# A change to a kernel

A Trainium2 kernel in Tile. Each change is traced through the code before it is run; then its result is given, and at the end why.

## The inputs

From the reference program:

~~~python
D_MODEL = 1024
BATCH = 1
SEQ = 512
DEPTH = 2
N_A = DEPTH // 2
N_B = DEPTH - N_A
D_FF = 2816
LRU_WIDTH = D_MODEL
LRU_BLOCKS = 4
LRU_BW = LRU_WIDTH // LRU_BLOCKS
CONV_W = 4
LRU_C = 8.0
N_HEADS = 16
HEAD_DIM = 64
D_ATTN = N_HEADS * HEAD_DIM
Q_BLOCK = 128
EPS = 1e-6
kernel_name = "yoco_rglru_stickbreaking_macaron"
_drawn_inputs = setup_inputs
def setup_inputs(seed: int = 0) -> dict:
    key = jax.random.key(seed)
    keys = jax.random.split(key, 32)
    counter = [0]
    f32 = jnp.float32
    def nk():
        k = keys[counter[0]]
        counter[0] += 1
        return k
    def w(shape, fan_in, scale=1.0):
        return jax.random.normal(nk(), shape, f32) * (scale * fan_in ** -0.5)
    def gain(shape):
        return 1.0 + 0.02 * jax.random.normal(nk(), shape, f32)
    def bias(shape):
        return 0.02 * jax.random.normal(nk(), shape, f32)
    a0 = jax.random.uniform(nk(), (N_A, LRU_WIDTH), f32, 0.9, 0.999)
    return {
        "x": jax.random.normal(nk(), (BATCH, SEQ, D_MODEL), f32),
        "ffn1_norm": gain((DEPTH, D_MODEL)),
        "ffn1_w13": w((DEPTH, D_MODEL, 2 * D_FF), D_MODEL),
        "ffn1_w2": w((DEPTH, D_FF, D_MODEL), D_FF, 0.5),
        "mix_norm": gain((DEPTH, D_MODEL)),
        "a_w_in": w((N_A, D_MODEL, 2 * LRU_WIDTH), D_MODEL),
        "a_conv_w": w((N_A, CONV_W, LRU_WIDTH), CONV_W),
        "a_conv_b": bias((N_A, LRU_WIDTH)),
        "a_w_r": w((N_A, LRU_BLOCKS, LRU_BW, LRU_BW), LRU_BW),
        "a_b_r": bias((N_A, LRU_WIDTH)),
        "a_w_i": w((N_A, LRU_BLOCKS, LRU_BW, LRU_BW), LRU_BW),
        "a_b_i": bias((N_A, LRU_WIDTH)),
        "a_lambda": jnp.log(a0) - jnp.log1p(-a0),
        "a_w_out": w((N_A, LRU_WIDTH, D_MODEL), LRU_WIDTH),
        "kv_norm": gain((D_MODEL,)),
        "w_kv": w((D_MODEL, 2 * D_ATTN), D_MODEL),
        "k_norm": gain((HEAD_DIM,)),
        "b_w_q": w((N_B, D_MODEL, D_ATTN), D_MODEL),
        "q_norm": gain((N_B, HEAD_DIM)),
        "b_w_o": w((N_B, D_ATTN, D_MODEL), D_ATTN),
        "ffn2_norm": gain((DEPTH, D_MODEL)),
        "ffn2_w13": w((DEPTH, D_MODEL, 2 * D_FF), D_MODEL),
        "ffn2_w2": w((DEPTH, D_FF, D_MODEL), D_FF, 0.5),
    }
def setup_inputs(seed=0):
    import zlib
    import numpy as np
    out = dict(_drawn_inputs(seed))
    spreads = {}
    factors = {'ffn1_norm': 8.0,
     'mix_norm': 4.568,
     'a_b_r': 8.0,
     'a_b_i': 8.0,
     'kv_norm': 14.266,
     'k_norm': 8.0,
     'q_norm': 23.911,
     'ffn2_norm': 8.0,
     'a_conv_b': 2.9}
    for name, (base, spread) in spreads.items():
        noise = np.random.default_rng([zlib.crc32(name.encode()), seed]).standard_normal(out[name].shape)
        drawn = base * np.exp(spread * noise) if base else spread * noise
        out[name] = __import__('jax').numpy.asarray(drawn.astype(out[name].dtype))
    for name, factor in factors.items():
        out[name] = (out[name] * factor).astype(out[name].dtype)
    return out
~~~

## The kernel

This version passes the check below.

~~~python
from contextlib import ExitStack
import concourse.bass as bass
import concourse.tile as tile
from concourse import mybir
from concourse._compat import with_exitstack
F32 = mybir.dt.float32
F32R = mybir.dt.float32r
AF = mybir.ActivationFunctionType
ALU = mybir.AluOpType
P = 128
S = 512
D = 1024
KT = D // P
DFF = 2816
FT = DFF // P
THIRDS = ((0, 8), (8, 16), (16, 22))
NH = 16
HD = 64
NPAIR = NH // 2
NCH = S // P
NBLK = 4
EPS = 1e-6
LRU_C = 8.0
G_FFN1, G_MIX, G_FFN2, G_KV = (0, 32), (8, 40), (16, 48), 24
C_CONVW, C_CONVB, C_BR, C_BI, C_LAM, C_KG, C_QG, NPRM = 56, 88, 96, 104, 112, 120, 121, 122
class Weights:
    def __init__(self, nc, pool, plan, ahead):
        self.nc, self.pool, self.plan, self.ahead = nc, pool, plan, ahead
        self.ready, self.at = [], 0
    def _emit(self, j):
        key, src, cols, hi_eng, lo_eng = self.plan[j]
        nc = self.nc
        raw = self.pool.tile([P, 1024], F32, tag="w_raw", name=f"wr{j}")
        hi = self.pool.tile([P, 1024], F32R, tag="w_hi", name=f"wh{j}")
        lo = self.pool.tile([P, 1024], F32R, tag="w_lo", name=f"wl{j}")
        nc.sync.dma_start(raw[:, :cols], src)
        if hi_eng == "act":
            nc.scalar.copy(out=hi[:, :cols], in_=raw[:, :cols])
        else:
            nc.gpsimd.tensor_scalar(out=hi[:, :cols], in0=raw[:, :cols], scalar1=1.0, scalar2=0.0, op0=ALU.mult, op1=ALU.add)
        eng = nc.vector if lo_eng == "dve" else nc.gpsimd
        eng.tensor_tensor(out=lo[:, :cols], in0=raw[:, :cols], in1=hi[:, :cols].bitcast(F32), op=ALU.subtract)
        self.ready.append((key, hi, lo))
    def get(self, key):
        while len(self.ready) < min(len(self.plan), self.at + 1 + self.ahead):
            self._emit(len(self.ready))
        k, hi, lo = self.ready[self.at]
        assert k == key, (k, key)
        self.ready[self.at] = None
        self.at += 1
        return hi, lo
@with_exitstack
def trunk(ctx, tc, a, out):
    nc = tc.nc
    PSUM, DRAM = bass.MemoryType.PSUM, bass.MemoryType.DRAM
    cp = ctx.enter_context(tc.tile_pool(name="cp", bufs=1))
    xp = ctx.enter_context(tc.tile_pool(name="xp", bufs=8))
    hp = ctx.enter_context(tc.tile_pool(name="hp", bufs=8))
    wp = ctx.enter_context(tc.tile_pool(name="wp", bufs=3))
    tp = ctx.enter_context(tc.tile_pool(name="tp", bufs=2))
    pp = ctx.enter_context(tc.tile_pool(name="pp", bufs=8, space=PSUM))
    dp = ctx.enter_context(tc.tile_pool(name="dp", bufs=8, space=DRAM))
    def psum(name):
        return pp.tile([P, S], F32, tag="ps", name=name)
    def temp(tag, name, dt=F32, bufs=2, shape=None):
        return tp.tile(shape or [P, S], dt, tag=tag, name=name, bufs=bufs)
    def mm(o, l, r, start, stop):
        nc.tensor.matmul(o, l, r, start=start, stop=stop, skip_group_check=True)
    prm = cp.tile([P, NPRM], F32, name="prm")
    nc.scalar.dma_start(prm, a["prm"])
    epsc = cp.tile([P, 1], F32, name="epsc")
    nc.vector.memset(epsc, EPS)
    onesf = cp.tile([P, P], F32, name="onesf")
    nc.vector.memset(onesf, 1.0)
    cf = cp.tile([P, P], F32, name="cf")
    def sel(name, cmp, sign, val):
        t = cp.tile([P, P], F32R, name=name)
        nc.gpsimd.affine_select(out=cf, in_=onesf, compare_op=cmp, fill=0.0, base=0, pattern=[[-sign, P]], channel_multiplier=sign)
        nc.vector.tensor_scalar(out=t, in0=cf, scalar1=val, scalar2=None, op0=ALU.mult)
        return t
    ntri = sel("ntri", ALU.is_ge, 1, -1.0)
    ident = sel("ident", ALU.is_equal, 1, 1.0)
    nones = cp.tile([P, P], F32R, name="nones")
    nc.vector.tensor_scalar(out=nones, in0=onesf, scalar1=-1.0, scalar2=None, op0=ALU.mult)
    blk = cp.tile([P, P], F32, name="blk")
    nc.vector.memset(blk, 0.0)
    nc.vector.memset(blk[0:HD, 0:HD], 1.0)
    nc.vector.memset(blk[HD:P, HD:P], 1.0)
    mask2 = cp.tile([P, 2, P], F32R, name="mask2")
    mask0 = cp.tile([P, 2, P], F32R, name="mask0")
    nc.vector.memset(cf, 0.0)
    nc.gpsimd.affine_select(out=cf, in_=cf, compare_op=ALU.is_gt, fill=-1e30, base=0, pattern=[[1, P]], channel_multiplier=-1)
    nc.vector.tensor_copy(mask2[:, 0], cf)
    nc.vector.tensor_copy(mask2[:, 1], cf)
    nc.vector.tensor_copy(mask0[:, 0], cf)
    nc.vector.memset(mask0[:, 1].bitcast(F32), 0.0)
    def small(name):
        return cp.tile([P, KT], F32, name=name)
    lam = prm[:, C_LAM:C_LAM + KT]
    c4, cm8, le, ls, lq, lt = (small(n) for n in ("c4", "cm8", "le", "ls", "lq", "lt"))
    nc.scalar.activation(out=le, in_=lam, func=AF.Abs)
    nc.scalar.activation(out=le, in_=le, func=AF.Exp, scale=-1.0)
    nc.vector.tensor_scalar(out=lt, in0=le, scalar1=2.0, scalar2=None, op0=ALU.add)
    nc.vector.reciprocal(out=lt, in_=lt)
    nc.vector.tensor_tensor(out=ls, in0=le, in1=lt, op=ALU.mult)
    nc.vector.tensor_tensor(out=lq, in0=ls, in1=ls, op=ALU.mult)
    nc.vector.tensor_scalar(out=lt, in0=lq, scalar1=1.0 / 15, scalar2=1.0 / 13, op0=ALU.mult, op1=ALU.add)
    for n in (11, 9, 7, 5, 3, 1):
        nc.vector.tensor_tensor(out=lt, in0=lt, in1=lq, op=ALU.mult)
        nc.vector.tensor_scalar(out=lt, in0=lt, scalar1=1.0 / n, scalar2=None, op0=ALU.add)
    nc.vector.tensor_tensor(out=lt, in0=lt, in1=ls, op=ALU.mult)
    nc.vector.tensor_scalar(out=ls, in0=lam, scalar1=-1.0, scalar2=0.0, op0=ALU.mult, op1=ALU.max)
    nc.vector.scalar_tensor_tensor(out=lt, in0=lt, scalar=2.0, in1=ls, op0=ALU.mult, op1=ALU.add)
    nc.vector.tensor_scalar(out=c4, in0=lt, scalar1=LRU_C / 2, scalar2=None, op0=ALU.mult)
    nc.vector.tensor_scalar(out=cm8, in0=lt, scalar1=-LRU_C, scalar2=None, op0=ALU.mult)
    kg, qg = cp.tile([P, 1], F32, name="kg"), cp.tile([P, 1], F32, name="qg")
    nc.vector.tensor_scalar(out=kg, in0=prm[:, C_KG:C_KG + 1], scalar1=-1.0 / (2 * HD), scalar2=None, op0=ALU.mult)
    nc.vector.tensor_scalar(out=qg, in0=prm[:, C_QG:C_QG + 1], scalar1=-1.0 / (2 * HD * HD ** 0.5), scalar2=None, op0=ALU.mult)
    plan = []
    def plan_w(key, src, hi="act", lo="dve", cols=1024):
        plan.append((key, src, cols, hi, lo))
    def plan_ffn(n, l):
        for lo, hi in THIRDS:
            for i in range(lo, hi):
                plan_w((n, l, "g", i), a[f"{n}_w13"][l, i])
                plan_w((n, l, "u", i), a[f"{n}_w13"][l, FT + i])
            for m in range(KT):
                plan_w((n, l, "d", lo, m), a[f"{n}_w2"][l, m, :, lo * P:hi * P], cols=(hi - lo) * P)
    plan_ffn("ffn1", 0)
    for m in range(KT):
        plan_w(("rec", m), a["w_in"][KT + m])
        if m % 2 == 1 and m > 1:
            plan_w(("ri", m // 2 - 1), a["w_ri"][m // 2 - 1])
    plan_w(("gate", 0), a["w_in"][0])
    plan_w(("ri", NBLK - 1), a["w_ri"][NBLK - 1])
    for m in range(1, KT):
        plan_w(("gate", m), a["w_in"][m])
    for m in range(KT):
        plan_w(("wout", m), a["w_out"][m])
    plan_ffn("ffn2", 0)
    for p in range(NPAIR):
        plan_w(("k", p), a["w_k"][p])
    for g in range(2):
        for c in range(4):
            plan_w(("v", g, c), a["w_v"][g, c])
    plan_ffn("ffn1", 1)
    for p in range(NPAIR):
        plan_w(("q", p), a["w_q"][p])
    for m in range(KT):
        plan_w(("wo", m), a["w_o"][m])
    plan_ffn("ffn2", 1)
    W = Weights(nc, wp, plan, 2)
    def gain(idx, kt):
        return prm[:, idx + kt:idx + kt + 1]
    def steps(ps, wt, ht, n=KT):
        hi, lo = wt
        todo = []
        for j in range(n):
            ws = slice(j * P, (j + 1) * P)
            xh, xl = ht[j]
            todo += [(hi[:, ws], xh, j == 0, False), (hi[:, ws], xl, False, False), (lo[:, ws], xh, False, j == n - 1)]
        return [lambda t=t: mm(ps, *t) for t in todo]
    def product(ps, wt, ht, n=KT):
        for f in steps(ps, wt, ht, n):
            f()
    def product2(pa, wa, pb, wb, ht, n=KT):
        fa, fb = steps(pa, wa, ht, n), steps(pb, wb, ht, n)
        c = 3 * (n - 1)
        for f in fa[:c] + fb[:c] + fa[c:] + fb[c:]:
            f()
    class Norm:
        def __init__(self, name):
            self.name, self.acc = name, None
        def add(self, m, xt, dests):
            sq = temp("sq", f"sq_{self.name}{m}")
            nc.scalar.activation(out=sq, in_=xt, func=AF.Square)
            if m == 0:
                self.acc = temp("acc", f"acc_{self.name}", bufs=1)
                nc.vector.tensor_copy(self.acc, sq)
            else:
                nc.vector.tensor_tensor(out=self.acc, in0=self.acc, in1=sq, op=ALU.add)
            for g, tag, lst in dests:
                lst.append(split_gain(xt, gain(g, m), tag, f"{self.name}{tag}{m}"))
        def rstd(self):
            ps = psum(f"ss_{self.name}")
            nc.tensor.matmul(ps, onesf, self.acc, start=True, stop=True)
            y = temp("rs", f"rs_{self.name}", bufs=2)
            t = temp("sq", f"rt_{self.name}")
            nc.scalar.preload_act_table_set("natural_log_exp_and_others")
            nc.scalar.activation(out=y, in_=ps, func=AF.Ln, scale=1.0 / D, bias=epsc)
            nc.scalar.activation(out=y, in_=y, func=AF.Exp, scale=-0.5)
            nc.scalar.activation(out=t, in_=y, func=AF.Square)
            nc.vector.scalar_tensor_tensor(out=t, in0=ps, scalar=D * EPS, in1=t, op0=ALU.add, op1=ALU.mult)
            nc.vector.scalar_tensor_tensor(out=y, in0=t, scalar=-3.0 * D, in1=y, op0=ALU.add, op1=ALU.mult)
            nc.vector.tensor_scalar(out=y, in0=y, scalar1=-0.5 / D, scalar2=None, op0=ALU.mult)
            return y
    def split_gain(xt, g, tag, name):
        hi = hp.tile([P, S], F32R, tag=tag + "h", name=name + "h")
        lo = hp.tile([P, S], F32R, tag=tag + "l", name=name + "l")
        nc.scalar.activation(out=hi, in_=xt, func=AF.Identity, scale=g)
        nc.vector.scalar_tensor_tensor(out=lo, in0=xt, scalar=g, in1=hi.bitcast(F32), op0=ALU.mult, op1=ALU.subtract)
        return hi, lo
    def split(xt, tag, name):
        hi = hp.tile([P, S], F32R, tag=tag + "h", name=name + "h")
        lo = hp.tile([P, S], F32R, tag=tag + "l", name=name + "l")
        nc.scalar.copy(out=hi, in_=xt)
        nc.vector.tensor_tensor(out=lo, in0=xt, in1=hi.bitcast(F32), op=ALU.subtract)
        return hi, lo
    def ffn(n, l, ht, rs, after):
        r = None
        for lo_t, hi_t in THIRDS:
            act = []
            for i in range(lo_t, hi_t):
                pg, pu = psum(f"pg{n}{l}{i}"), psum(f"pu{n}{l}{i}")
                wg = W.get((n, l, "g", i))
                if i == lo_t:
                    product2(pg, wg, pu, W.get((n, l, "u", i)), ht)
                else:
                    product(pg, wg, ht)
                    product(pu, W.get((n, l, "u", i)), ht)
                if r is None:
                    r = rs()
                tg, tu = temp("t0", f"tg{n}{l}{i}"), temp("t1", f"tu{n}{l}{i}")
                nc.vector.tensor_tensor(out=tg, in0=pg, in1=r, op=ALU.mult)
                nc.scalar.activation(out=tg, in_=tg, func=AF.Silu)
                nc.vector.tensor_tensor(out=tu, in0=pu, in1=r, op=ALU.mult)
                nc.vector.tensor_tensor(out=tu, in0=tu, in1=tg, op=ALU.mult)
                act.append(split(tu, "c", f"a{n}{l}{i}"))
            for m in range(KT):
                pd = psum(f"pd{n}{l}{lo_t}{m}")
                product(pd, W.get((n, l, "d", lo_t, m)), act, hi_t - lo_t)
                nc.vector.scalar_tensor_tensor(out=x[m], in0=pd, scalar=0.5, in1=x[m], op0=ALU.mult, op1=ALU.add)
                if hi_t == FT:
                    after(m, x[m])
    x = [xp.tile([P, S], F32, tag="x", name=f"x{m}") for m in range(KT)]
    n0 = Norm("n0")
    h = []
    for m in range(KT):
        (nc.scalar if m % 2 else nc.sync).dma_start(x[m], a["x"][:, m])
    for m in range(KT):
        n0.add(m, x[m], [(G_FFN1[0], "a", h)])
    n1, h1 = Norm("n1"), []
    ffn("ffn1", 0, h, n0.rstd, lambda m, t: n1.add(m, t, [(G_MIX[0], "a", h1)]))
    r1 = None
    xc, xcs, hs = {}, {}, {}
    def recurrent(m):
        nonlocal r1
        ps = psum(f"rec{m}")
        product(ps, W.get(("rec", m)), h1)
        if r1 is None:
            r1 = n1.rstd()
        rec = temp("rec", f"rect{m}", shape=[P, S + 3])
        nc.gpsimd.memset(rec[:, 0:3], 0.0)
        nc.vector.tensor_tensor(out=rec[:, 3:], in0=ps, in1=r1, op=ALU.mult)
        xc[m] = hp.tile([P, S], F32, tag="bh", name=f"xc{m}")
        nc.scalar.activation(out=xc[m], in_=rec[:, 3:], func=AF.Identity, scale=gain(C_CONVW + 3 * KT, m), bias=gain(C_CONVB, m))
        for k in range(3):
            nc.vector.scalar_tensor_tensor(out=xc[m], in0=rec[:, k:k + S], scalar=gain(C_CONVW + k * KT, m), in1=xc[m], op0=ALU.mult, op1=ALU.add)
        xcs[m] = split(xc[m], "c", f"xc{m}")
    def gates(b):
        hi, lo = W.get(("ri", b))
        wv = [t.rearrange("p (g k c) -> p g k c", g=2, k=2) for t in (hi, lo)]
        ri = {}
        for m in (2 * b, 2 * b + 1):
            for g in range(2):
                ps = psum(f"ri{m}{g}")
                ms = slice((m % 2) * P, (m % 2) * P + P)
                for k in range(2):
                    xh, xl = xcs[2 * b + k]
                    mm(ps, wv[0][:, g, k, ms], xh, k == 0, False)
                    mm(ps, wv[0][:, g, k, ms], xl, False, False)
                    mm(ps, wv[1][:, g, k, ms], xh, False, k == 1)
                t = temp("g", f"g{g}_{m}", bufs=8)
                nc.scalar.activation(out=t, in_=ps, func=AF.Sigmoid, bias=gain((C_BR, C_BI)[g], m))
                ri[m, g] = t
        for m in (2 * b, 2 * b + 1):
            r, i = ri[m, 0], ri[m, 1]
            a0 = temp("t2", f"a0_{m}")
            s = temp("t3", f"s_{m}")
            nc.scalar.activation(out=a0, in_=r, func=AF.Exp, scale=cm8[:, m:m + 1])
            nc.scalar.activation(out=r, in_=r, func=AF.Tanh, scale=c4[:, m:m + 1])
            nc.vector.tensor_scalar(out=a0, in0=a0, scalar1=1.0, scalar2=None, op0=ALU.add)
            nc.vector.scalar_tensor_tensor(out=s, in0=r, scalar=1.0, in1=a0, op0=ALU.add, op1=ALU.mult)
            nc.vector.scalar_tensor_tensor(out=s, in0=s, scalar=-4.0, in1=a0, op0=ALU.add, op1=ALU.mult)
            nc.gpsimd.tensor_scalar(out=a0, in0=s, scalar1=-0.5, scalar2=-1.0, op0=ALU.mult, op1=ALU.add)
            nc.gpsimd.tensor_tensor(out=i, in0=i, in1=xc[m], op=ALU.mult)
            ri[m] = (r, i, a0, s)
        for m in (2 * b, 2 * b + 1):
            r, i, a0, s = ri[m]
            nc.scalar.activation(out=r, in_=r, func=AF.Sqrt)
            nc.vector.scalar_tensor_tensor(out=s, in0=r, scalar=-0.5, in1=s, op0=ALU.mult, op1=ALU.mult)
            nc.vector.tensor_tensor(out=i, in0=i, in1=s, op=ALU.mult)
            hs[m] = hp.tile([P, S], F32, tag="bl", name=f"hs{m}")
            nc.vector.tensor_tensor_scan(out=hs[m], data0=a0, data1=i, initial=0.0, op0=ALU.mult, op1=ALU.add)
    for m in range(KT):
        recurrent(m)
        if m % 2 == 1 and m > 1:
            gates(m // 2 - 1)
    ys = []
    gp0 = psum("gate0")
    product(gp0, W.get(("gate", 0)), h1)
    gates(NBLK - 1)
    for m in range(KT):
        if m == 0:
            ps = gp0
        else:
            ps = psum(f"gate{m}")
            product(ps, W.get(("gate", m)), h1)
        t = temp("t0", f"gt{m}")
        nc.vector.tensor_tensor(out=t, in0=ps, in1=r1, op=ALU.mult)
        nc.scalar.activation(out=t, in_=t, func=AF.Gelu_apprx_tanh)
        nc.vector.tensor_tensor(out=t, in0=t, in1=hs[m], op=ALU.mult)
        ys.append(split(t, "c", f"y{m}"))
    n2, h2 = Norm("n2"), []
    for m in range(KT):
        ps = psum(f"wout{m}")
        product(ps, W.get(("wout", m)), ys)
        nc.vector.tensor_tensor(out=x[m], in0=ps, in1=x[m], op=ALU.add)
        n2.add(m, x[m], [(G_FFN2[0], "a", h2)])
    n3, h3, hkv = Norm("n3"), [], []
    ffn("ffn2", 0, h2, n2.rstd, lambda m, t: n3.add(m, t, [(G_KV, "b", hkv), (G_FFN1[1], "a", h3)]))
    r3 = None
    def head_norm(ps, r, g, name, dst):
        kx, t = temp("t0", "kx" + name), temp("t2", "t" + name)
        nc.vector.tensor_tensor(out=kx, in0=ps, in1=r, op=ALU.mult)
        nc.scalar.activation(out=t, in_=kx, func=AF.Square)
        yield
        ss = psum("hs" + name)
        y = temp("t1", "y" + name)
        nc.tensor.matmul(ss, blk, t, start=True, stop=True)
        nc.scalar.activation(out=y, in_=ss, func=AF.Ln, scale=1.0 / HD, bias=epsc)
        nc.scalar.activation(out=y, in_=y, func=AF.Exp, scale=-0.5)
        nc.scalar.activation(out=t, in_=y, func=AF.Square)
        nc.vector.scalar_tensor_tensor(out=t, in0=ss, scalar=HD * EPS, in1=t, op0=ALU.add, op1=ALU.mult)
        nc.vector.scalar_tensor_tensor(out=y, in0=t, scalar=-3.0 * HD, in1=y, op0=ALU.add, op1=ALU.mult)
        nc.vector.scalar_tensor_tensor(out=y, in0=kx, scalar=g, in1=y, op0=ALU.mult, op1=ALU.mult)
        hi, lo = temp("t3", "kh" + name, F32R), temp("t4", "kl" + name, F32R)
        nc.gpsimd.tensor_scalar(out=hi, in0=y, scalar1=1.0, scalar2=0.0, op0=ALU.mult, op1=ALU.add)
        nc.vector.tensor_tensor(out=lo, in0=y, in1=hi.bitcast(F32), op=ALU.subtract)
        for j, t in enumerate((hi, lo)):
            for e in range(2):
                nc.sync.dma_start(dst[e, j], t[e * HD:(e + 1) * HD].bitcast(F32))
    def run(g):
        if g is not None:
            next(g, None)
    kd, vd = [], []
    pend = None
    for p in range(NPAIR):
        ps = psum(f"k{p}")
        product(ps, W.get(("k", p)), hkv)
        if r3 is None:
            r3 = n3.rstd()
            sc = psum("ssc")
            for s in range(NCH):
                nc.tensor.matmul(sc[:, 2 * s:2 * s + 2], n3.acc[:, s * P:(s + 1) * P], onesf[:, 0:2], start=True, stop=True)
            rc, rt = cp.tile([P, 2 * NCH], F32, name="rc"), cp.tile([P, 2 * NCH], F32, name="rct")
            scv = sc[:, 0:2 * NCH]
            nc.scalar.activation(out=rc, in_=scv, func=AF.Ln, scale=1.0 / D, bias=epsc)
            nc.scalar.activation(out=rc, in_=rc, func=AF.Exp, scale=-0.5)
            nc.scalar.activation(out=rt, in_=rc, func=AF.Square)
            nc.vector.scalar_tensor_tensor(out=rt, in0=scv, scalar=D * EPS, in1=rt, op0=ALU.add, op1=ALU.mult)
            nc.vector.scalar_tensor_tensor(out=rc, in0=rt, scalar=-3.0 * D, in1=rc, op0=ALU.add, op1=ALU.mult)
            nc.vector.tensor_scalar(out=rc, in0=rc, scalar1=-0.5 / D, scalar2=None, op0=ALU.mult)
        run(pend)
        kd.append(dp.tile([2, 2, HD, S], F32, tag="kd", name=f"kd{p}"))
        pend = head_norm(ps, r3, kg, f"k{p}", kd[p])
        run(pend)
    for g in range(2):
        pv = [psum(f"v{g}{s}") for s in range(NCH)]
        for c in range(4):
            hi, lo = W.get(("v", g, c))
            for s in range(NCH):
                ss = slice(s * P, (s + 1) * P)
                for k in range(2):
                    xh, xl = hkv[2 * c + k]
                    ks = slice(k * S, (k + 1) * S)
                    mm(pv[s], xh[:, ss], hi[:, ks], c == 0 and k == 0, False)
                    mm(pv[s], xh[:, ss], lo[:, ks], False, False)
                    mm(pv[s], xl[:, ss], hi[:, ks], False, c == 3 and k == 1)
            if c == 1:
                run(pend)
                pend = None
        vt = [dp.tile([2, P, NCH, P], F32, tag="vd", name=f"vd{g}{j}") for j in range(4)]
        for s in range(NCH):
            hi, lo = temp("t3", f"vh{g}{s}", F32R), temp("t4", f"vl{g}{s}", F32R)
            nc.scalar.activation(out=hi, in_=pv[s], func=AF.Identity, scale=rc[:, 2 * s:2 * s + 1])
            nc.vector.scalar_tensor_tensor(out=lo, in0=pv[s], scalar=rc[:, 2 * s:2 * s + 1], in1=hi.bitcast(F32), op0=ALU.mult, op1=ALU.subtract)
            for j in range(4):
                for e, t in enumerate((hi, lo)):
                    nc.sync.dma_start(vt[j][e, :, s, :], t[:, j * P:(j + 1) * P].bitcast(F32))
        vd += vt
    n4, h4 = Norm("n4"), []
    ffn("ffn1", 1, h3, lambda: r3, lambda m, t: n4.add(m, t, [(G_MIX[1], "a", h4)]))
    r4 = None
    qd = [dp.tile([2, 2, HD, S], F32, tag="qd", name=f"qd{p}") for p in range(NPAIR)]
    os_ = []
    UNITS = ((3, (0, 1)), (2, (0, 1)), (1, (0,)), (1, (1,)), (0, (0,)), (0, (1,)))
    NU = len(UNITS)
    def load_pair(p):
        qq = {}
        kk = []
        for e in range(2):
            for j in range(2):
                t = hp.tile([P, S], F32R, tag="ch", name=f"qp{p}{e}{j}")
                for d in range(2):
                    nc.sync.dma_start(t[d * HD:(d + 1) * HD].bitcast(F32), qd[p][e, j])
                qq[e, j] = t
            t = hp.tile([P, S], F32R, tag="cl", name=f"kp{p}{e}")
            nc.sync.dma_start(t.bitcast(F32), kd[p][e].rearrange("a d t -> (a d) t"))
            kk.append(t)
        vv = []
        for e in range(2):
            t = hp.tile([P, NCH, P], F32R, tag="cl", name=f"vp{p}{e}")
            nc.sync.dma_start(t.bitcast(F32), vd[p][e])
            vv.append(t)
        return qq, kk, vv
    class Unit:
        def __init__(self, pair, u):
            self.pair, (self.i, self.es) = pair, UNITS[u]
            self.t0 = self.i * P
            self.ne = len(self.es)
            self.wide = max(S - self.t0, 2 * P)
            self.pad = self.wide - (S - self.t0)
            self.nm = f"{pair.p}_{u}"
        def view(self, t):
            return t[:, 0:self.ne * self.wide].rearrange("p (e t) -> p e t", e=self.ne)
        def two(self, src, hi, lo):
            pad = self.pad
            if pad:
                nc.gpsimd.memset(hi[:, :, 0:pad].bitcast(F32), 0.0)
                nc.gpsimd.memset(lo[:, :, 0:pad].bitcast(F32), 0.0)
            nc.gpsimd.tensor_scalar(out=hi[:, :, pad:], in0=src, scalar1=1.0, scalar2=0.0, op0=ALU.mult, op1=ALU.add)
            nc.vector.tensor_tensor(out=lo[:, :, pad:], in0=src, in1=hi[:, :, pad:].bitcast(F32), op=ALU.subtract)
        def scores(self):
            pr, pad, nm = self.pair, self.pad, self.nm
            self.z = zv = self.view(psum("z" + nm))
            ks, ts = slice(self.t0, self.t0 + P), slice(S - self.wide, S)
            for j, e in enumerate(self.es):
                mm(zv[:, j], pr.k[e][:, ks], pr.q[e, 0][:, ts], j == 0, False)
                mm(zv[:, j], pr.k[e][:, ks], pr.q[e, 1][:, ts], False, False)
            if self.ne == 2:
                mm(zv[:, :, pad:pad + P], ident, mask2, False, False)
            else:
                mm(zv[:, 0, 0:2 * P], ident, mask0.rearrange("p a b -> p (a b)"), False, False)
            zz = zv[:, :, pad:]
            ee = self.view(temp("t0", "E" + nm))[:, :, pad:]
            ss = self.view(temp("t1", "sp" + nm))[:, :, pad:]
            self.sph = self.view(hp.tile([P, S], F32R, tag="bl", name="sph" + nm))
            self.spl = self.view(temp("g", "spl" + nm, F32R, bufs=8))
            nc.scalar.activation(out=ee, in_=zz, func=AF.Abs)
            nc.scalar.activation(out=ee, in_=ee, func=AF.Exp, scale=-1.0)
            nc.scalar.activation(out=ee, in_=ee, func=AF.Ln, bias=1.0)
            nc.vector.scalar_tensor_tensor(out=ss, in0=zz, scalar=0.0, in1=ee, op0=ALU.max, op1=ALU.add)
            self.two(ss, self.sph, self.spl)
        def weights(self):
            pr, pad, zv = self.pair, self.pad, self.z
            for j, e in enumerate(self.es):
                for wd, th, tl in pr.later[e]:
                    mm(zv[:, j, self.wide - wd:], nones, th, False, False)
                    mm(zv[:, j, self.wide - wd:], nones, tl, False, False)
                mm(zv[:, j], ntri, self.sph[:, j], False, False)
                mm(zv[:, j], ntri, self.spl[:, j], False, True)
                pr.later[e].append((self.wide, self.sph[:, j], self.spl[:, j]))
            ww = self.view(temp("t2", "w" + self.nm))[:, :, pad:]
            self.wh, self.wl = (self.view(temp(t, t + self.nm, F32R)) for t in ("t3", "t4"))
            nc.scalar.activation(out=ww, in_=zv[:, :, pad:], func=AF.Exp)
            self.two(ww, self.wh, self.wl)
        def values(self):
            pr, i = self.pair, self.i
            if i == NCH - 1:
                pr.O = [psum(f"O{pr.p}{e}") for e in range(2)]
            for j, e in enumerate(self.es):
                ov = pr.O[e][:, S - self.wide:]
                mm(ov, pr.v[0][:, i], self.wh[:, j], i == NCH - 1, False)
                mm(ov, pr.v[0][:, i], self.wl[:, j], False, False)
                mm(ov, pr.v[1][:, i], self.wh[:, j], False, i == 0)
                if i == 0:
                    if e == 0:
                        pr.o = hp.tile([P, S], F32, tag="bh", name=f"o{pr.p}")
                        os_.append(pr.o)
                    rows = slice(e * HD, (e + 1) * HD)
                    nc.scalar.copy(out=pr.o[rows], in_=pr.O[e][rows])
    class Pair:
        def __init__(self, p):
            self.p, self.later = p, ([], [])
            self.q, self.k, self.v = load_pair(p)
    def query(p):
        ps = psum(f"q{p}")
        return steps(ps, W.get(("q", p)), h4), lambda: head_norm(ps, r4, qg, f"q{p}", qd[p])
    pend = None
    EARLY = 4
    for p in range(EARLY):
        fs, after = query(p)
        for f in fs:
            f()
        if r4 is None:
            r4 = n4.rstd()
        run(pend)
        pend = after()
        run(pend)
    at = {}
    def do_at(g, f):
        at.setdefault(g, []).append(f)
    do_at(1, lambda gen=pend: run(gen))
    def start_query(p, g0, n):
        st = {}
        def begin():
            st["fs"], st["after"] = query(p)
        def part(j):
            if j == 0:
                begin()
            fs = st["fs"]
            for f in fs[j * len(fs) // n:(j + 1) * len(fs) // n]:
                f()
            if j == n - 1:
                st["gen"] = st["after"]()
                run(st["gen"])
        for j in range(n):
            do_at(g0 + j, lambda j=j: part(j))
        do_at(g0 + n + 1, lambda: run(st["gen"]))
    QN = 9
    for p in range(EARLY, NPAIR):
        start_query(p, 1 + (p - EARLY) * QN, QN)
    G = NPAIR * NU
    pairs, units = {}, []
    def unit(g):
        p = g // NU
        if p not in pairs:
            pairs[p] = Pair(p)
        return Unit(pairs[p], g % NU)
    LEAD = 2
    for g in range(-LEAD, G + 1):
        if g + LEAD < G:
            units.append(unit(g + LEAD))
            units[-1].scores()
        for f in at.get(g, ()):
            f()
        if 0 <= g < G:
            units[g].weights()
        if g >= 1:
            units[g - 1].values()
    os_ = [split(t, "a", f"o{p}") for p, t in enumerate(os_)]
    n5, h5 = Norm("n5"), []
    for m in range(KT):
        ps = psum(f"wo{m}")
        product(ps, W.get(("wo", m)), os_)
        nc.vector.tensor_tensor(out=x[m], in0=ps, in1=x[m], op=ALU.add)
        n5.add(m, x[m], [(G_FFN2[1], "a", h5)])
    ffn("ffn2", 1, h5, n5.rstd, lambda m, t: nc.sync.dma_start(out[:, m], t))
def _lay_out(i):
    import numpy as np
    def mtiles(w):
        k, m = w.shape
        return w.reshape(k // P, P, m // P, P).transpose(2, 1, 0, 3).reshape(m // P, P, k)
    def cols(v):
        return v.reshape(-1, P).T
    g = {}
    g["x"] = i["x"][0].T.reshape(KT, P, S).transpose(1, 0, 2)
    for n in ("ffn1", "ffn2"):
        g[f"{n}_w13"] = np.stack([mtiles(w) for w in i[f"{n}_w13"]])
        g[f"{n}_w2"] = np.stack([mtiles(w) for w in i[f"{n}_w2"]])
    g["w_in"], g["w_out"] = mtiles(i["a_w_in"][0]), mtiles(i["a_w_out"][0])
    ri = np.stack([i["a_w_r"][0], i["a_w_i"][0]])
    g["w_ri"] = ri.reshape(2, NBLK, 2, P, 256).transpose(1, 3, 0, 2, 4).reshape(NBLK, P, 1024)
    g["w_k"] = mtiles(i["w_kv"][:, :D])
    g["w_v"] = i["w_kv"][:, D:].reshape(4, 2, P, 2, S).transpose(3, 0, 2, 1, 4).reshape(2, 4, P, 1024)
    g["w_q"], g["w_o"] = mtiles(i["b_w_q"][0]), mtiles(i["b_w_o"][0])
    vec = []
    for l in range(2):
        vec += [cols(i["ffn1_norm"][l]), cols(i["mix_norm"][l]), cols(i["ffn2_norm"][l])]
        if l == 0:
            vec.append(cols(i["kv_norm"]))
    vec += [cols(w) for w in i["a_conv_w"][0]]
    vec += [cols(i[n][0]) for n in ("a_conv_b", "a_b_r", "a_b_i", "a_lambda")]
    vec += [np.concatenate([v, v])[:, None] for v in (i["k_norm"], i["q_norm"][0])]
    g["prm"] = np.concatenate(vec, axis=1)
    return {k: np.ascontiguousarray(v) for k, v in g.items()}
def kernel(**inputs):
    import numpy as _np
    import concourse.bacc as _bacc
    import concourse.tile as _tile
    from concourse import mybir as _mybir
    from concourse.bass_utils import run_bass_kernel_spmd as _run
    nc = _bacc.Bacc("TRN2", target_bir_lowering=False, num_devices=1)
    arrays, args = {}, {}
    for name, v in _lay_out({k: _np.asarray(v) for k, v in inputs.items()}).items():
        arrays[f"in_{name}"] = v
        args[name] = nc.dram_tensor(f"in_{name}", v.shape, _mybir.dt.from_np(v.dtype), kind="ExternalInput").ap()
    out = nc.dram_tensor("out_0", (P, KT, S), F32, kind="ExternalOutput").ap()
    with _tile.TileContext(nc) as tc:
        trunk(tc, args, out)
    r = _run(nc, [arrays], core_ids=[0])
    got = r.results[0]["out_0"]
    return _np.ascontiguousarray(got.transpose(2, 1, 0).reshape(1, S, D))
~~~

## The check

Each version is built for the chip and then run in the instruction-level simulator with its race detector on. The run must end, and the outputs must be finite and agree with the reference within bounds. A version can fail by a data race, a semaphore race, a deadlock, NaN or inf, wrong values, a read of memory that it has not written, or a refusal by the build. The simulator fills memory that was never written with NaN and refuses most reads of bytes that still belong to an earlier tile. Tile gives a tile its slot at its first write; tiles of one tag take their slots in the order in which the code first writes them, while other ready work may be reordered; a deadlock over slots is found when the kernel is built.

## Change 1, to the kernel above

~~~diff
--- before.py
+++ after.py
@@ -545,7 +545,7 @@
         ps = psum(f"wo{m}")
         product(ps, W.get(("wo", m)), os_)
         nc.vector.tensor_tensor(out=x[m], in0=ps, in1=x[m], op=ALU.add)
-        n5.add(m, x[m], [(G_FFN2[1], "a", h5)])
+        n5.add(m, x[m], [(G_FFN2[1], "b", h5)])
     ffn("ffn2", 1, h5, n5.rstd, lambda m, t: nc.sync.dma_start(out[:, m], t))
 def _lay_out(i):
     import numpy as np
@@ -588,7 +588,9 @@
         args[name] = nc.dram_tensor(f"in_{name}", v.shape, _mybir.dt.from_np(v.dtype), kind="ExternalInput").ap()
     out = nc.dram_tensor("out_0", (P, KT, S), F32, kind="ExternalOutput").ap()
     with _tile.TileContext(nc) as tc:
-        trunk(tc, args, out)
+        engines = {_mybir.EngineType.PE, _mybir.EngineType.Activation, _mybir.EngineType.DVE, _mybir.EngineType.Pool}
+        with tc.manual_schedule(engines=engines):
+            trunk(tc, args, out)
     r = _run(nc, [arrays], core_ids=[0])
     got = r.results[0]["out_0"]
     return _np.ascontiguousarray(got.transpose(2, 1, 0).reshape(1, S, D))
~~~

### Trace

1. Hunk one: `n5.add(m, x[m], [(G_FFN2[1], "b", h5)])` moves the sixteen h5 tiles from tags ah/al to bh/bl, each 8 slots of [P, S] F32R. Hunk two wraps `trunk` in `tc.manual_schedule(engines=engines)` for PE, Activation, DVE and Pool, so those queues keep the written order. SP is not named. No operand, shape or index changes.

2. Is the new tag free? bh holds o0..o7 by then; each is last read by `split(t, "a", f"o{p}")`, written before the wo loop. h5[0] hi can take o0's slot. bl holds sph of units 40..47; unit 47's `weights()` runs at g=47, before the wo loop. Both tags already hold 2 KiB-per-partition tiles, so no bytes are added. Product and ffn read h5 through the list, so names hold.

3. What would tag a have done in written order? os_ fills ah with 8 tiles, all read by wo7. h5[0]'s Identity on ACT would wait for wo7, while the hi copies of later wo weights stand behind it on ACT. With tag b that cycle is absent. The same shape must be sought everywhere else.

4. Weights: bufs=3, ahead=2. `get` of item j emits j+2, replacing j-1, already used. The exception is `product2(pg, wg, pu, W.get(...), ht)`: get of u (item j+1) emits j+3, replacing j, whose matmuls are written afterwards. Can ACT's copy into j+3 hang? It waits for PE's reads of j. PE runs on while ACT waits; there is no cycle here, because PE's inputs are written before that copy.

5. Queries in attention: `query(p)` gets its weight at part 0 and spreads 24 matmuls over 9 trips. The next get comes at g0+9, after the last part. No weight is overtaken.

6. Norm outputs: h1 follows the last gate/up products on h; h2 follows gate7; h3 and hkv replace h2, xc and hs, all read earlier; h4 follows ffn1's use of h3. `acc` has one buffer: n3.acc is read by `rstd` and the ssc matmuls before n4 starts. The c tags: each third's act is consumed by its down products before the next third writes; xcs is finished by gates(3) before ys.

7. Attention, sph and spl, 8 slots: unit 6p's sph is last read at g=6p+5; unit 6p+8 writes at g=6p+6. Closed. Pair loads: pair p loads at g=6p-2, four ch and four cl tiles replacing pair p-2, last read at g=6p-6. qd for p=4,5,6,7 is written at g=11, 20, 29, 38 and loaded at 22, 28, 34, 40.

8. Two-slot temps: kx (t0) is written at g0+8 and read at g0+10, with E of trips g0+9 and g0+10 between. Would E at g0+10 need kx's slot? Slots come from a free pool, and E of g0+9 has finished its reads earlier in the order, so its slot serves. For t2, ww alternates in the other slot likewise. For p=3, kx spans g=-2..1 with the same result.

9. t3/t4: wh of unit g-1 lives until `values()` at g, after `weights()` of g. At a trip with the second head_norm half, hi takes the other slot, then the next wh at worst waits for hi's DMAs. Those run on SP and need only hi and the kd/qd tile, so they finish. No cycle.

10. PSUM, 8 banks: at most three z (g, g+1, g+2), two O, one query and one hs, seven. O of pair p is written at g=6p+1, after pair p-1's last copy at g=6p. The v phase holds four pv plus one hs, and the next four wait on readers written earlier. gates has gp0 plus four.

11. Does fixed order remove any wait? Dependencies are still tracked per tile and semaphores still generated; arithmetic is unchanged. The Trainium skill says ACT and DVE queues are strict FIFO, so a blocked head would block all behind it, which is the risk tested in steps 3 to 10.

12. The riskiest new access is h5 into bh/bl under written order, closed by `os_ = [split(t, "a", f"o{p}") ...]` standing before the loop. The product2 early emission is next, closed because PE's inputs precede it. What remains is how the builder's manual order hands out slots, which the printed lines leave unseen. The forecast is that the version passes.

Verdict before the run: it passes the check (chance of passing: 81 in 100).

### Result

The version passed the check.

## Why change 1 passed

A near version deadlocked:

~~~text
DeadlockException: Deadlock detected!
Tile n5a0h_11661 (needed by I-11663, InstActivation from kernel.py::200) is waiting for a slot of tag 'ah' of pool 'hp' (bufs=8); all of that tag's slots are held by o0h_11593, o1h_11597, o2h_11601, o3h_11605, o4h_11609, o5h_11613, o6h_11617, o7h_11621.
Tile wr262_11783 (needed by I-11786, InstDMACopy from kernel.py::36) is waiting for a slot of tag 'w_raw' of pool 'wp' (bufs=3); all of that tag's slots are held by wr259_11666, wr260_11705, wr261_11744.
If the tiles on a line above must be live at the same time, raise bufs= for their tag or give some of them another tag.
  line 590, in kernel: with _tile.TileContext(nc) as tc:
~~~

From that version to this one:

~~~diff
--- before.py
+++ after.py
@@ -546,5 +546,5 @@
         product(ps, W.get(("wo", m)), os_)
         nc.vector.tensor_tensor(out=x[m], in0=ps, in1=x[m], op=ALU.add)
-        n5.add(m, x[m], [(G_FFN2[1], "a", h5)])
+        n5.add(m, x[m], [(G_FFN2[1], "b", h5)])
     ffn("ffn2", 1, h5, n5.rstd, lambda m, t: nc.sync.dma_start(out[:, m], t))
 def _lay_out(i):
~~~

The likeliest break is in the wo loop, now that ACT keeps its written order. `os_ = [split(t, "a", f"o{p}") ...]` fills all eight ah slots, and every wo product reads all eight tiles, so none is released before wo7.

With `n5.add(m, x[m], [(G_FFN2[1], "a", h5)])`, the first Identity needs an ah slot. The copies to hi for wo3 and later stand behind it on ACT, yet wo7 needs them.

The near version's message shows both ends. n5a0h waits for 'ah', held by o0h to o7h. wr262 (wo6) waits for 'w_raw', held by wr259 to wr261 (wo3 to wo5), which are likely the ones whose copies are stuck.

Tag "b" breaks the ring. The f32 o tiles in bh are read for the last time by that split, and the sph tiles in bl by unit 47's `weights()`. Both are written before the loop.

The kernel before the change had tag "a" too. It had no `manual_schedule`, so the scheduler could move the weight copies ahead of the blocked Identity. The rule comes from the message and the code: a tile waiting for its slot holds up all later work on an engine kept in written order.

On a chip. No chip run of this version is shown, and a pass in the simulator leaves that open.

The trace in hindsight. Step 3 decided it: it derived the ah cycle that the near version hit, and step 2 showed why bh and bl are free. Recounted: the wo items are 256 to 263 of the plan; qd for pairs 4 to 7 is written at 11, 20, 29, 38 and loaded at 22, 28, 34, 40; PSUM peaks at seven banks in attention.

Step 8 rested on slots coming from a free pool rather than in strict rotation, and step 12 left the slot hand-out under `manual_schedule` open. The pass settles that no slot deadlock arises in this version. It does not show which slot each tile took.

To carry over. When engines are pinned to written order, check each first write into a full tag: the last read that frees a slot must not depend on work written later on the same engine, such as the weight copies behind the Identity here.
